# Boundary of the in-order scheduled region in the kernel's tail (last FFN2 output tile, final norm)

A Trainium2 kernel in Tile, reviewed for correctness before it was run.

## The reference

~~~python
import jax, jax.numpy as jnp
from jax import lax
import numpy as np
D_MODEL = 1024
BATCH = 1
SEQ = 512
DEPTH = 1
N_HEADS = 8
HEAD_DIM = 64
D_ATT = N_HEADS * HEAD_DIM
IDX_HEADS = 8
IDX_DIM = 32
TOPK_MAX = 256
Q_BLOCK = 128
D_RNN = 1024
RNN_BLOCKS = 16
RNN_BW = D_RNN // RNN_BLOCKS
CONV_W = 4
LRU_C = 8.0
D_FF = 2816
EPS = 1e-6
SPLITS = (D_ATT, HEAD_DIM, HEAD_DIM, IDX_HEADS * IDX_DIM, IDX_DIM, IDX_HEADS,
          D_RNN, D_RNN, D_MODEL, D_MODEL)
N_IN = sum(SPLITS)
kernel_name = "hybrid_dsa_rglru_macaron"
def rmsnorm(x, g):
    x32 = x.astype(jnp.float32)
    y = x32 * lax.rsqrt(jnp.mean(x32 * x32, axis=-1, keepdims=True) + EPS)
    return (y * g.astype(jnp.float32)).astype(x.dtype)
def swiglu(x, w_gate, w_up, w_down):
    return (jax.nn.silu(x @ w_gate) * (x @ w_up)) @ w_down
def split_columns(z):
    offsets = [int(o) for o in np.cumsum(SPLITS)[:-1]]
    return jnp.split(z, offsets, axis=-1)
def causal_dwconv(x, w, b):
    c = x.shape[-1]
    y = lax.conv_general_dilated(
        x, w[:, None, :], window_strides=(1,), padding=[(CONV_W - 1, 0)],
        dimension_numbers=("NWC", "WIO", "NWC"), feature_group_count=c)
    return y + b
def block_diag_linear(x, w, b):
    bsz, s, _ = x.shape
    xb = x.reshape(bsz, s, RNN_BLOCKS, RNN_BW)
    return jnp.einsum("bsni,nij->bsnj", xb, w).reshape(bsz, s, D_RNN) + b
def rg_lru(x, w_a, b_a, w_x, b_x, lam):
    r = jax.nn.sigmoid(block_diag_linear(x, w_a, b_a).astype(jnp.float32))
    i = jax.nn.sigmoid(block_diag_linear(x, w_x, b_x).astype(jnp.float32))
    log_a = -LRU_C * r * jax.nn.softplus(-lam.astype(jnp.float32))
    a = jnp.exp(log_a)
    u = jnp.sqrt(-jnp.expm1(2.0 * log_a)) * i * x.astype(jnp.float32)
    def combine(left, right):
        a1, b1 = left
        a2, b2 = right
        return a1 * a2, a2 * b1 + b2
    _, h = lax.associative_scan(combine, (a, u), axis=1)
    return h.astype(x.dtype)
def dsa_attention(q, k, v, qi, ki, wi):
    bsz, s = k.shape[0], k.shape[1]
    topk = min(TOPK_MAX, s // 4)
    nb = s // Q_BLOCK
    key_pos = jnp.arange(s)
    def to_blocks(t):
        return jnp.moveaxis(t.reshape((bsz, nb, Q_BLOCK) + t.shape[2:]), 1, 0)
    def one_block(args):
        q_b, qi_b, wi_b, start = args
        q_pos = start + jnp.arange(Q_BLOCK)
        causal = key_pos[None, :] <= q_pos[:, None]
        logits = jnp.einsum("bqhd,bsd->bqhs", qi_b.astype(jnp.float32),
                            ki.astype(jnp.float32)) * (IDX_DIM ** -0.5)
        score = jnp.einsum("bqhs,bqh->bqs", jax.nn.relu(logits), wi_b.astype(jnp.float32))
        score = jnp.where(causal[None], score, -jnp.inf)
        _, idx = lax.top_k(score, topk)
        valid = idx <= q_pos[None, :, None]
        k_sel = jax.vmap(lambda kk, ii: kk[ii])(k, idx)
        v_sel = jax.vmap(lambda vv, ii: vv[ii])(v, idx)
        sc = jnp.einsum("bqhd,bqkd->bqhk", q_b, k_sel).astype(jnp.float32) * (HEAD_DIM ** -0.5)
        sc = jnp.where(valid[:, :, None, :], sc, -jnp.inf)
        p = jax.nn.softmax(sc, axis=-1)
        return jnp.einsum("bqhk,bqkd->bqhd", p.astype(v.dtype), v_sel)
    starts = jnp.arange(nb) * Q_BLOCK
    out = lax.map(one_block, (to_blocks(q), to_blocks(qi), to_blocks(wi), starts))
    return jnp.moveaxis(out, 0, 1).reshape(bsz, s, N_HEADS * HEAD_DIM)
def hybrid_mixer(h, w_in, conv_w, conv_b, rg_wa, rg_ba, rg_wx, rg_bx, rg_lam,
                 w_att_proj, w_rnn_proj, w_out):
    bsz, s, _ = h.shape
    z = h @ w_in
    q, k, v, qi, ki, wi, xr, gr, ga_logit, gr_logit = split_columns(z)
    att = dsa_attention(q.reshape(bsz, s, N_HEADS, HEAD_DIM), k, v,
                        qi.reshape(bsz, s, IDX_HEADS, IDX_DIM), ki,
                        wi * (IDX_HEADS ** -0.5))
    xr = causal_dwconv(xr, conv_w, conv_b)
    rnn = rg_lru(xr, rg_wa, rg_ba, rg_wx, rg_bx, rg_lam) * jax.nn.gelu(gr)
    merged = (jax.nn.sigmoid(ga_logit) * (att @ w_att_proj)
              + jax.nn.sigmoid(gr_logit) * (rnn @ w_rnn_proj))
    return merged @ w_out
def setup_inputs(seed: int = 0) -> dict:
    key = jax.random.key(seed)
    ks = jax.random.split(key, 24)
    f32 = jnp.float32
    def w(k, shape, fan_in):
        return jax.random.normal(k, shape, f32) * (fan_in ** -0.5)
    def gain(k, shape):
        return 1.0 + 0.01 * jax.random.normal(k, shape, f32)
    u = jax.random.uniform(ks[13], (DEPTH, D_RNN), f32, minval=0.9, maxval=0.999)
    a0 = u ** (1.0 / LRU_C)
    lam = jnp.log(a0) - jnp.log1p(-a0)
    return {
        "x": jax.random.normal(ks[0], (BATCH, SEQ, D_MODEL), f32),
        "ffn1_norm": gain(ks[1], (DEPTH, D_MODEL)),
        "ffn1_wg": w(ks[2], (DEPTH, D_MODEL, D_FF), D_MODEL),
        "ffn1_wu": w(ks[3], (DEPTH, D_MODEL, D_FF), D_MODEL),
        "ffn1_wd": w(ks[4], (DEPTH, D_FF, D_MODEL), D_FF),
        "mix_norm": gain(ks[5], (DEPTH, D_MODEL)),
        "w_in": w(ks[6], (DEPTH, D_MODEL, N_IN), D_MODEL),
        "conv_w": w(ks[7], (DEPTH, CONV_W, D_RNN), CONV_W),
        "conv_b": 0.01 * jax.random.normal(ks[8], (DEPTH, D_RNN), f32),
        "rg_wa": w(ks[9], (DEPTH, RNN_BLOCKS, RNN_BW, RNN_BW), RNN_BW),
        "rg_ba": 0.01 * jax.random.normal(ks[10], (DEPTH, D_RNN), f32),
        "rg_wx": w(ks[11], (DEPTH, RNN_BLOCKS, RNN_BW, RNN_BW), RNN_BW),
        "rg_bx": 0.01 * jax.random.normal(ks[12], (DEPTH, D_RNN), f32),
        "rg_lam": lam,
        "w_att_proj": w(ks[14], (DEPTH, D_ATT, D_MODEL), D_ATT),
        "w_rnn_proj": w(ks[15], (DEPTH, D_RNN, D_MODEL), D_RNN),
        "w_out": w(ks[16], (DEPTH, D_MODEL, D_MODEL), D_MODEL),
        "ffn2_norm": gain(ks[17], (DEPTH, D_MODEL)),
        "ffn2_wg": w(ks[18], (DEPTH, D_MODEL, D_FF), D_MODEL),
        "ffn2_wu": w(ks[19], (DEPTH, D_MODEL, D_FF), D_MODEL),
        "ffn2_wd": w(ks[20], (DEPTH, D_FF, D_MODEL), D_FF),
        "final_norm": gain(ks[21], (D_MODEL,)),
    }
def reference(x, ffn1_norm, ffn1_wg, ffn1_wu, ffn1_wd, mix_norm, w_in, conv_w, conv_b,
              rg_wa, rg_ba, rg_wx, rg_bx, rg_lam, w_att_proj, w_rnn_proj, w_out,
              ffn2_norm, ffn2_wg, ffn2_wu, ffn2_wd, final_norm):
    for l in range(DEPTH):
        x = x + 0.5 * swiglu(rmsnorm(x, ffn1_norm[l]), ffn1_wg[l], ffn1_wu[l], ffn1_wd[l])
        x = x + hybrid_mixer(rmsnorm(x, mix_norm[l]), w_in[l], conv_w[l], conv_b[l],
                             rg_wa[l], rg_ba[l], rg_wx[l], rg_bx[l], rg_lam[l],
                             w_att_proj[l], w_rnn_proj[l], w_out[l])
        x = x + 0.5 * swiglu(rmsnorm(x, ffn2_norm[l]), ffn2_wg[l], ffn2_wu[l], ffn2_wd[l])
    return rmsnorm(x, final_norm)
_drawn_inputs = setup_inputs
def setup_inputs(seed=0):
    import zlib
    import numpy as np
    out = dict(_drawn_inputs(seed))
    spreads = {}
    factors = {'ffn1_norm': 8.0,
     'mix_norm': 7.183,
     'conv_b': 12.101,
     'rg_ba': 64.0,
     'rg_bx': 64.0,
     'ffn2_norm': 55.463,
     'final_norm': 30.109}
    for name, (base, spread) in spreads.items():
        noise = np.random.default_rng([zlib.crc32(name.encode()), seed]).standard_normal(out[name].shape)
        drawn = base * np.exp(spread * noise) if base else spread * noise
        out[name] = __import__('jax').numpy.asarray(drawn.astype(out[name].dtype))
    for name, factor in factors.items():
        out[name] = (out[name] * factor).astype(out[name].dtype)
    return out
~~~

## The kernel before

This version passed the check below.

Parts that the change does not touch are left out, as marked.

~~~python
from contextlib import ExitStack
import numpy as np
import concourse.bass as bass
import concourse.tile as tile
from concourse import mybir
from concourse._compat import with_exitstack
from concourse.masks import make_identity
F32 = mybir.dt.float32
F32R = mybir.dt.float32r
AF = mybir.ActivationFunctionType
ALU = mybir.AluOpType
P = 128
S = 512
D = 1024
KD = D // P
DFF = 2816
KF = DFF // P
NH = 8
HD = 64
TOPK = 128
QB = 128
NQ = S // QB
EPS = 1e-6
NEG = -3.0e38
TAKEN = -3.4e38
SPLIT = -3.2e38
ENGINES = {mybir.EngineType.PE, mybir.EngineType.DVE, mybir.EngineType.Activation, mybir.EngineType.Pool, mybir.EngineType.SP}
CHUNKS = ((0, 7), (7, 14), (14, 22))
EARLY, LATE, SLACK, HEADS = 0.3, 1.0, 1.5, 4
AHEAD = 3
SLACKI = 2.5
GROUP = 2
AS = 3
SLOTS = 60
RAWS = 3
QLAG = 10.0
WARM = 8
HS = S // 2
LEAD = 4
APART = 10
DIRECT = 4
ORDER = """
# ... lines 43 to 47 left out
V_CW, V_CB, V_BA, V_BX, V_LAM = 32, 64, 72, 80, 88
NV = 96
class Plan:
    HOP = {"PE": 0.2, "DVE": 0.12, "ACT": 0.12, "POOL": 0.15, "SP": 0.0, "DMA": 0.0}
    SAME = 0.08
# ... lines 53 to 91 left out
    def drop(self, *tiles):
        for held in self.live.values():
            for t in tiles:
                if t.name in held:
                    held[t.name] = True
    def free(self, tag, bufs):
        held, now = self.live.setdefault(tag, {}), self.time["PE"]
# ... lines 99 to 101 left out
class Planned:
    TABLES = {"Exp": "exp", "Tanh": "exp", "Silu": "silu", "Sqrt": "sqrt", "Sigmoid": "sigmoid"}
# ... lines 104 to 145 left out
def hybrid_kernel(ctx, tc, xt, vec, w1u, w1d, wm, wki, wrg, watt, wrnn, wout, w2u, w2d, both):
# ... lines 147 to 150 left out
    V, A = plan.engine("DVE", nc.vector), plan.engine("ACT", nc.scalar)
    G, T = plan.engine("POOL", nc.gpsimd), plan.engine("PE", nc.tensor)
    Q = plan.engine("SP", nc.sync)
    const = ctx.enter_context(tc.tile_pool(name="const", bufs=1))
    resid = ctx.enter_context(tc.tile_pool(name="resid", bufs=1))
    big = ctx.enter_context(tc.tile_pool(name="big", bufs=SLOTS))
    ptp = ctx.enter_context(tc.tile_pool(name="ptp", bufs=1))
    raw = ctx.enter_context(tc.tile_pool(name="raw", bufs=RAWS))
    wsp = ctx.enter_context(tc.tile_pool(name="wsp", bufs=3))
    tmp = ctx.enter_context(tc.tile_pool(name="tmp", bufs=4))
    patt = ctx.enter_context(tc.tile_pool(name="patt", bufs=3))
    small = ctx.enter_context(tc.tile_pool(name="small", bufs=4))
    psp = ctx.enter_context(tc.tile_pool(name="psp", bufs=4, space=bass.MemoryType.PSUM))
# ... lines 164 to 169 left out
    def slot(dt=F32, name="s"):
        return plan.take("slot", big.tile([P, S], dt, tag="slot", name=nm(name)))
    def work(name="t", cols=S):
        return plan.take("tmp", tmp.tile([P, cols], F32, tag="tmp", name=nm(name)))
    def awork(name="a"):
        return patt.tile([P, S], F32, tag="att", name=nm(name))
    def psum(tag="mm"):
        return psp.tile([P, S], F32, tag=tag, name=nm(tag))
    def psaux():
        return psum("aux")
    vt = const.tile([P, NV], F32, name="vt")
    x = [resid.tile([P, S], F32, name=f"x{k}") for k in range(KD)]
    ident = const.tile([P, P], F32, name="ident")
    mean = const.tile([P, P], F32, name="mean")
    epst = const.tile([P, 1], F32, name="epst")
    acc = resid.tile([P, S], F32, name="acc")
    rstd = resid.tile([P, S], F32, name="rstd")
    def col(base, k):
        return vt[:, base + k:base + k + 1]
    WMAX = KD * P
    def wtiles(cols):
        r = raw.tile([P, WMAX], F32, tag="raw", name=nm("wr"))[:, :cols]
        h = wsp.tile([P, WMAX], F32R, tag="wh", name=nm("wh"))[:, :cols]
        l = wsp.tile([P, WMAX], F32R, tag="wl", name=nm("wl"))[:, :cols]
# ... lines 194 to 202 left out
    def mm3(ps, w, c, y, start, stop):
# ... lines 204 to 207 left out
        T.matmul(ps, l[:, c], yh, start=False, stop=stop)
    def gemm(ps, w, ys, ks, first=True, last=True, m=P, since=0, upto=None):
        n = len(ks)
        for i, k in list(enumerate(ks))[since:upto]:
# ... lines 212 to 220 left out
    def norm_sum(k):
        if k == 0:
            square(k, acc, A)
        else:
# ... lines 225 to 227 left out
            plan.drop(sq)
    def norm_tile(k, g, sums=True):
        if sums:
            norm_sum(k)
# ... lines 232 to 237 left out
    def norm_steps(*sums, blocks=range(NQ)):
# ... lines 239 to 246 left out
        sd = small.tile([P, NQ], F32, tag="st", name=nm("sd"))[:, :n]
        A.activation(sd, pc.rearrange("p (b c) -> p b c", c=QB)[:, :n, 0], AF.Sqrt, bias=epst)
        yield waits("DVE", sd)
        rs = small.tile([P, NQ], F32, tag="m8", name=nm("rs"))[:, :n]
# ... lines 251 to 261 left out
    def moving_operands(g):
        moving.update((n, []) for n in ("n11", "b21", "t2", "t1", "r", "q", "n22"))
        held = []
        for k in ("pth", "ptl"):
            t = ptp.tile([P, NQ * S], F32R, tag=k, name=nm("cm"))
# ... lines 267 to 311 left out
    def ffn_up(y, wu, n0, hs, g, waiting=(), given=()):
        H = KD // 2 * P
# ... lines 314 to 318 left out
        def fetch():
            if len(raws) < len(direct):
                r = raw.tile([P, WMAX], F32, tag="raw", name=nm("wr"))
                Q.dma_start(r, wu[direct[len(raws)]])
                raws.append(r)
        def prepare_direct():
            r = raws[len(split_)]
            h, l = (wsp.tile([P, WMAX], F32R, tag=t, name=nm(t)) for t in ("wh", "wl"))
# ... lines 327 to 353 left out
        def load(w):
# ... lines 355 to 357 left out
            o.x = raw.tile([P, WMAX], F32, tag="raw", name=nm("wr"))
# ... lines 359 to 375 left out
        def prepare(i):
            p, w = stream[i]
            o = ws[w]
            if i % 2 == 0:
                units.append([wsp.tile([P, WMAX], F32R, tag=t, name=nm(t)) for t in ("wh", "wl")])
# ... lines 381 to 518 left out
    for _ in range(WARM):
        T.matmul(idle_ps[:, :P], mean, mean, start=True, stop=True)
    WS = [wtiles(KD * P) for _ in range(3)]
    WP = [psum() for _ in range(3)]
# ... lines 523 to 525 left out
    warm = small.tile([P, 1], F32, tag="st", name="warm")
    A.activation(warm, epst, AF.Silu)
    CH = 2
# ... lines 529 to 535 left out
    AH = [ptp.tile([P, NQ * S], F32, tag=k, name=nm("ahead")) for k in ("pth", "ptl")]
    AH = [t[:, i * WMAX:(i + 1) * WMAX] for t in AH for i in range(2)]
    for r, src in zip(AH, (w1u[1, 1], w1u[2, 0], w1u[2, 1], w1u[3, 0])):
        Q.dma_start(r, src)
    def given(r):
        h, l = (wsp.tile([P, WMAX], F32R, tag=t, name=nm(t)) for t in ("wh", "wl"))
# ... lines 542 to 560 left out
    cc = const.tile([P, 8], F32, name="cc")
# ... lines 562 to 603 left out
    def due(item, slack=None):
        if item[0] is None:
            return True
        which, tiles, na, nt, ns, key, nm, nw = item[0]
        now = plan.time["PE"]
# ... lines 609 to 619 left out
    def advance(items, item):
        try:
            item[0] = next(item[1])
            return True
        except StopIteration:
            items.remove(item)
            return False
    found = []
    def masks():
# ... lines 629 to 635 left out
        for n in range(len(steps) + 4):
# ... lines 637 to 665 left out
            if n < len(steps):
# ... lines 667 to 669 left out
                pl = pls[qb, h] = aux()
                T.matmul(pl[:, :nk], QI[h][:, qb * QB:(qb + 1) * QB], KI[:, :nk], start=True, stop=True)
                if n == len(steps) - 1:
                    plan.drop(KI)
                    ready.add("index")
    def top_keys():
        for _ in range(1, NQ):
# ... lines 677 to 681 left out
            for r in range(TOPK // 8):
                m8 = small.tile([P, 8], F32, tag="m8", name=nm("m8"))
# ... lines 684 to 689 left out
    def head(qb, half, j, out, before):
# ... lines 691 to 695 left out
        KH, KL = KV
        vvv = VV[0].rearrange("p (b c) -> p b c", c=P)
        yield waits("PE", QS[h], KL, aux=1)
        sc = aux()
        T.matmul(sc[:, :nw], QS[h][:, qs], KH[:, :nw], start=True, stop=False)
        T.matmul(sc[:, :nw], QS[h][:, qs], KL[:, :nw], start=False, stop=True)
        yield waits("DVE", sc, am, att=1)
        pm = att("pm")
        st = small.tile([P, 4], F32, tag="st", name=nm("st"))
# ... lines 705 to 725 left out
        if not out:
            out["n"] = 0
            for k in ("pth", "ptl"):
                out[k] = ptp.tile([P, NQ * S], F32R, tag=k, name=nm(k)).rearrange("p (b c) -> p b c", c=S)
# ... lines 730 to 759 left out
    def tick():
        for item in list(follow):
            while due(item) and advance(follow, item):
                pass
        moved = True
        while moved:
            moved = False
# ... lines 767 to 850 left out
    wi = const.tile([P, NQ * 8], F32, name="wi")
    KI = slot(F32R, "KI")
    QI = []
    for k in ("pth", "ptl"):
        q = ptp.tile([P, NQ * S], F32R, tag=k, name=nm("QI"))
        QI.extend(q[:, j * S:(j + 1) * S] for j in range(4))
    KV, VV, QS = [], [], []
    gates, ATT, rnn, hrec, RN, SGR, SGA, M, MS, y2 = [], [], [], [], [], [], [], [], [], []
    YN = []
# ... lines 860 to 914 left out
    def key_value(ps):
# ... lines 916 to 920 left out
        KH, KL = slot(F32R, "KH"), slot(F32R, "KL")
# ... lines 922 to 956 left out
    def recurrent(t):
        def then(ps):
# ... lines 959 to 975 left out
            for b in range(2):
                pgs.append(main())
                mm3(pgs[b], w, slice(b * P, (b + 1) * P), (xh, xl), True, True)
            plan.drop(w[0], xh, xl)
            yield waits("ACT", *pgs, slots=2)
# ... lines 981 to 992 left out
            gates.clear()
            for _, r, _ in group[:-1]:
                A.activation(r, r, AF.Sigmoid)
            ths = []
            for t_, r, _ in group:
                yield waits("ACT", r, slots=1, tmps=1)
                c = cc[:, t_:t_ + 1]
                th = slot(F32, "th")
                A.activation(th, r, AF.Tanh, scale=c)
                A.activation(r, r, AF.Exp, scale=c)
                a2 = work("a2")
                A.activation(a2, r, AF.Square)
                yield waits("DVE", a2)
                V.scalar_tensor_tensor(th, a2, 1.0, th, op0=ALU.add, op1=ALU.mult)
                plan.drop(a2)
                ths.append(th)
            yield waits("ACT", th)
            for th in ths:
                A.activation(th, th, AF.Sqrt, scale=-1.0)
            for th, (_, r, i) in zip(ths, group):
                yield waits("DVE", i, th)
                V.scalar_tensor_tensor(i, i, 0.5, th, op0=ALU.mult, op1=ALU.mult)
                V.tensor_tensor_scan(th, r, i, 0.0, ALU.mult, ALU.add)
                plan.drop(r, i)
                hrec.append(th)
        return then
    GK, GC = (2 / np.pi) ** 0.5, 0.044715
    def gelu_gate(t):
        def then(ps):
            yield waits("ACT", ps, slots=1, tmps=1)
            ge, gu = slot(F32, "ge"), work("gu")
            A.activation(gu, ps, AF.Square)
            A.activation(ge, ps, AF.Copy)
            plan.drop(ps)
            yield waits("DVE", ge)
            V.scalar_tensor_tensor(gu, gu, 1 / GC, ge, op0=ALU.add, op1=ALU.mult)
            yield waits("ACT", gu)
            A.activation(gu, gu, AF.Tanh, scale=GK * GC)
            yield waits("DVE", gu)
            V.scalar_tensor_tensor(ge, gu, 1.0, ge, op0=ALU.add, op1=ALU.mult)
            plan.drop(gu)
            while len(hrec) <= t:
                yield waits("SP")
            yield waits("DVE", hrec[t])
            V.scalar_tensor_tensor(ge, ge, 0.5, hrec[t], op0=ALU.mult, op1=ALU.mult)
            plan.drop(hrec[t])
            rnn.append(ge)
            if t < KD - 1:
                return
            for ge in rnn:
                yield waits("ACT", ge, slots=2)
                rh, rl = slot(F32R, "rh"), slot(F32R, "rl")
                A.activation(rh, ge, AF.Copy)
                yield waits("DVE", rh)
                V.tensor_sub(rl, ge, f(rh))
                plan.drop(ge)
                RN.append((rh, rl))
        return then
    def merge_gate(SG, early=False):
        def then(ps):
            yield waits("DVE" if early else "ACT", ps, slots=1, **({"key": "norm"} if early else {}))
            sg = slot(F32, "sg")
            SG.append(sg)
            if early:
                V.tensor_mul(sg, ps, rstd)
                yield waits("ACT", sg)
                A.activation(sg, sg, AF.Tanh, scale=0.5)
            else:
                A.activation(sg, ps, AF.Tanh, scale=0.5)
            plan.drop(ps)
        return then
    def merge_rnn(ps):
        m = SGR.pop(0)
        yield waits("DVE", m)
        V.scalar_tensor_tensor(m, m, 1.0, ps, op0=ALU.add, op1=ALU.mult)
        plan.drop(ps)
        M.append(m)
        if len(M) == KD:
            for r in RN:
                plan.drop(*r)
    def merge_att(ps):
        sg = SGA.pop(0)
        yield waits("DVE", sg)
        V.scalar_tensor_tensor(sg, sg, 1.0, ps, op0=ALU.add, op1=ALU.mult)
        plan.drop(ps)
        m = M.pop(0)
        V.tensor_add(sg, sg, m)
        plan.drop(m)
        yield waits("ACT", sg, slots=2)
        mh, ml = slot(F32R, "mh"), slot(F32R, "ml")
        A.activation(mh, sg, AF.Copy)
        yield waits("DVE", mh)
        V.tensor_sub(ml, sg, f(mh))
        plan.drop(sg)
        MS.append((mh, ml))
    def output(t):
        def then(ps):
            V.scalar_tensor_tensor(x[t], ps, 0.5, x[t], op0=ALU.mult, op1=ALU.add)
            plan.drop(ps)
            yield waits("ACT", x[t], slots=2, tmps=1)
            y2.append(norm_tile(t, V_G2))
        return then
    class Late:
        def __init__(self, got):
            self.got = got
        def __getitem__(self, k):
            while len(self.got()) <= k:
                idle()
            return self.got()[k]
    AT = []
    def split_attention():
        while active or todo:
            yield waits("SP")
        for at in ATT:
            yield waits("ACT", at, slots=2)
            h, l = slot(F32R, "ath"), slot(F32R, "atl")
            A.activation(h, at, AF.Copy)
            yield waits("DVE", h)
            V.tensor_sub(l, at, f(h))
            plan.drop(at)
            AT.append((h, l))
    yn = Late(lambda: YN)
    kinds = {
        "i": lambda t: (wm[5 + t], KD, y, index_query(t)),
        "k": lambda t: (wki, KD, y, index_key, 40),
        "v": lambda t: (wm[4], KD, y, key_value),
        "e": lambda t: (wm[31 + t], KD, y, merge_gate(SGR, True)),
        "q": lambda t: (wm[t], KD, yn, query(t)),
        "x": lambda t: (wm[7 + t], KD, yn, recurrent(t)),
        "g": lambda t: (wm[15 + t], KD, yn, gelu_gate(t)),
        "r": lambda t: (wm[31 + t], KD, yn, merge_gate(SGR)),
        "a": lambda t: (wm[23 + t], KD, yn, merge_gate(SGA)),
        "R": lambda t: (wrnn[t], KD, Late(lambda: RN), merge_rnn),
        "A": lambda t: (watt[t], 4, Late(lambda: AT), merge_att),
        "O": lambda t: (wout[t], KD, Late(lambda: MS), output(t)),
    }
    order = ORDER.split()
    for job in order:
        dense(*kinds[job[0]](int(job[1:])))
    order = dict((job, n) for n, job in enumerate(order))
    jobs[0] += (normalize,)
    jobs[order["R1"]] += (split_attention,)
    for t in range(KD):
        jobs[max(0, order[f"x{t}"] - AHEAD)] += (lambda t=t: gate_weights(t),)
    lasts[max(n for job, n in order.items() if job[0] in "ikve")] = y
    lasts[max(n for job, n in order.items() if job[0] in "qxgra")] = YN
    with tc.manual_schedule(engines=ENGINES):
        run_jobs()
    hs = []
    ffn_up(y2, w2u, 0, hs, V_G2)
    def done(n):
        sq = acc if n == 0 else work("sq")
        square(n, sq, A)
        if n:
            V.tensor_add(acc, acc, sq)
        A.activation(x[n], x[n], AF.Copy, scale=col(V_GF, n))
    ffn_down(hs, w2d, done, KD - 1)
    n, e = KD - 1, x[KD - 1]
    po, ws = psum(), []
    for a, b in CHUNKS:
        ws += [(wload(w2d[n, :, a * P:b * P], (b - a) * P), i) for i in range(b - a)]
    for k in range(APART):
        w, i = ws[k]
        mm3(po, w, slice(i * P, (i + 1) * P), hs[k], k == 0, k == APART - 1)
    V.scalar_tensor_tensor(e, po, 0.5, e, op0=ALU.mult, op1=ALU.add)
    last, scaled = work("last"), work("eg")
    steps = norm_steps(acc, last, blocks=(0, 1))
    next(steps)
    pc = psaux()
    for j in range(2):
        T.matmul(pc[:, j * QB:(j + 1) * QB], acc[:, (2 + j) * QB:(3 + j) * QB], mean, start=j == 0, stop=False)
    pos = [psum()[:, :HS] for _ in range(2)]
    def products(h, a, b):
        for k in range(a, b):
            w, i = ws[k]
            mm3(pos[h], w, slice(i * P, (i + 1) * P), [t[:, (lo, hi)[h]] for t in hs[k]], k == APART, k == KF - 1)
    def squares(c, ps):
        V.scalar_tensor_tensor(e[:, c], ps, 0.5, e[:, c], op0=ALU.mult, op1=ALU.add)
        V.tensor_mul(last[:, c], e[:, c], e[:, c])
    def finish(k):
        if k % 2 or k == 0:
            o.append(slot(F32, "o"))
        oc = o[-1].rearrange("p (k c) -> p k c", k=2)
        dst = oc[:, 1 - k % 2, :]
        if k < KD - 1:
            V.tensor_mul(dst, x[k][:, lo], rstd[:, lo])
        else:
            V.scalar_tensor_tensor(dst, x[k][:, lo], col(V_GF, k), rstd[:, lo], op0=ALU.mult, op1=ALU.mult)
        if k in (0, KD - 1):
            Q.dma_start(out[k], dst)
        elif k % 2 == 0:
            Q.dma_start(out[k - 1:k + 1].rearrange("k p c -> p k c"), oc)
    turned = {}
    def turn(k, j, src):
        if k % 4 == 0:
            turned[j, k // 4] = psum(("mm", "aux")[j == 1 and k == 4])
        T.transpose(turned[j, k // 4][:, k % 4 * QB:(k % 4 + 1) * QB], src[:, (2 + j) * QB:(3 + j) * QB], ident)
    o = []
    with tc.manual_schedule(engines=ENGINES):
        products(0, APART, KF)
    if True:
        squares(lo, pos[0])
        products(1, APART, APART + 3)
        for _ in range(3):
            next(steps)
        products(1, APART + 3, APART + 5)
        norm_rest(steps)
        products(1, APART + 5, KF)
        for k in range(KD - 3):
            finish(k)
        squares(hi, pos[1])
        A.activation(scaled[:, hi], e[:, hi], AF.Copy, scale=col(V_GF, n))
        for k, j in [(k, j) for j in range(2) for k in range(KD - 1)]:
            if (k, j) == (3, 1):
                for i in range(2):
                    T.matmul(pc[:, i * QB:(i + 1) * QB], last[:, (2 + i) * QB:(3 + i) * QB], mean, start=False, stop=i == 1)
            turn(k, j, x[k])
        for j in range(2):
            turn(n, j, scaled)
        sd, rs = (small.tile([P, NQ], F32, tag=t, name=nm("sd"))[:, :2] for t in ("st", "m8"))
        A.activation(sd, pc.rearrange("p (b c) -> p b c", c=QB)[:, :2, 0], AF.Sqrt, bias=epst)
        V.reciprocal(rs, sd)
        ot = [slot(F32, "ot") for _ in range(4)]
        for j in range(2):
            V.tensor_scalar(ot[2 * j], turned[j, 0], rs[:, j:j + 1], None, op0=ALU.mult)
            A.activation(ot[2 * j + 1], turned[j, 1], AF.Copy, scale=rs[:, j:j + 1])
            for i in range(2):
                Q.dma_start(turned_out[j, :, i * S:(i + 1) * S], ot[2 * j + i])
        for k in range(KD - 3, KD):
            finish(k)
def _tiles(w, kt, m=P):
    k, n = w.shape
    return w.reshape(kt, P, n // m, m).transpose(2, 1, 0, 3).reshape(n // m, P, kt * m)
def _cols(v):
    return v.reshape(-1, KD, P).transpose(2, 0, 1).reshape(P, -1)
def _layout(i):
    up = lambda g, u: np.stack([_tiles(g[0], KD), _tiles(u[0], KD)], axis=1)
    down = lambda d: _tiles(d[0], KF)
    w = i["w_in"][0]
    rg = np.zeros((KD, 2, 64, 2, 2, 64), np.float32)
    for n, g in enumerate(("rg_wa", "rg_wx")):
        for b in range(2):
            rg[:, b, :, n, b] = i[g][0].reshape(KD, 2, 64, 64)[:, b]
    rg = rg.reshape(KD, P, 2 * P)
    vec = np.concatenate(
        [_cols(i[n]) for n in ("ffn1_norm", "mix_norm", "ffn2_norm", "final_norm")]
        + [_cols(i["conv_w"][0]), _cols(i["conv_b"][0]), _cols(i["rg_ba"][0]), _cols(i["rg_bx"][0]), _cols(i["rg_lam"][0])], axis=1)
    return {
        "xt": i["x"][0].T.reshape(KD, P, S),
        "vec": vec,
        "w1u": up(i["ffn1_wg"], i["ffn1_wu"]),
        "w1d": down(i["ffn1_wd"]),
        "wm": _tiles(np.concatenate([w[:, :896], w[:, 936:]], axis=1), KD),
        "wki": _tiles(w[:, 896:936], KD, 40)[0],
        "wrg": rg,
        "watt": _tiles(i["w_att_proj"][0], 4),
        "wrnn": _tiles(i["w_rnn_proj"][0], KD),
        "wout": _tiles(i["w_out"][0], KD),
        "w2u": up(i["ffn2_wg"], i["ffn2_wu"]),
        "w2d": down(i["ffn2_wd"]),
    }
def kernel(**inputs):
    import concourse.bacc as bacc
    from concourse.bass_utils import run_bass_kernel_spmd as run
    arrays = {k: np.ascontiguousarray(v) for k, v in _layout({k: np.asarray(v) for k, v in inputs.items()}).items()}
    nc = bacc.Bacc("TRN2", target_bir_lowering=False, num_devices=1)
    args = [nc.dram_tensor(k, v.shape, mybir.dt.from_np(v.dtype), kind="ExternalInput").ap() for k, v in arrays.items()]
    args.append(nc.dram_tensor("out", (2, D * S // 2), F32, kind="ExternalOutput").ap())
    with tile.TileContext(nc) as tc:
        hybrid_kernel(tc, *args)
    r = run(nc, [arrays], core_ids=[0])
    first, second = r.results[0]["out"].reshape(2, D * S // 2)
    return np.concatenate([first.reshape(D, HS).T, second.reshape(HS, D)])[None]
~~~

## The change

The last output tile of the second FFN is computed in two column halves, so that the final norm of the first half overlaps the matmuls of the second. The change extends the manually scheduled region. It now also holds the residual add and squares of the low half and the first three weight blocks of the high half. This fixes the order of those steps among themselves on each engine. The rest of the tail stays with the automatic scheduler.

~~~diff
--- before.py
+++ after.py
@@ -1189,11 +1189,11 @@
         T.transpose(turned[j, k // 4][:, k % 4 * QB:(k % 4 + 1) * QB], src[:, (2 + j) * QB:(3 + j) * QB], ident)
     o = []
     with tc.manual_schedule(engines=ENGINES):
         products(0, APART, KF)
-    if True:
         squares(lo, pos[0])
         products(1, APART, APART + 3)
+    if True:
         for _ in range(3):
             next(steps)
         products(1, APART + 3, APART + 5)
         norm_rest(steps)
~~~

## The check

The check is the build for the chip, then a run in the instruction-level simulator with its race detector on. The run must end, and the outputs must be finite and agree with the reference within bounds. The ways it can end:

A. it passes
B. a data race: two accesses to the same memory (SBUF, PSUM or DRAM) that nothing orders, a PSUM bank conflict among them
C. a semaphore race: a wait that different increments can meet, or an increment or clear that is not ordered with a wait and can change what the wait sees
D. deadlock or hang: instructions wait on each other for ever, whether the build finds the cycle, the simulator stops, or the run times out
E. NaN or inf turns up in an output or on the way
F. wrong values: finite, but they differ from the reference by more than the check allows
G. a read of memory that was never written or still holds another tile's data, or an access out of bounds
H. the build refuses the kernel: no space, an operand or instruction that the hardware rules do not allow, or a check of the builder such as low-precision accumulation
I. the chip stops the program with an error

## The review, before the run

The statements and their program order are unchanged. Only `squares(lo, pos[0])` and `products(1, APART, APART + 3)` move from automatic to in-order scheduling. The arithmetic is therefore identical, and the open questions are ordering, slots and dependencies.

**PE order inside the block.** The first half issues k = 10..21, which is 12 `mm3` calls of three matmuls each, or 36 matmuls into `pos[0]`. Then k = 10..12 adds 9 matmuls into `pos[1]`. The second group does not depend on `squares`, so PE does not wait for VectorE between them. The remaining high-half blocks, 13–14 and 15–21, follow outside the block. They accumulate into the same tile, so tracked dependencies and PE order keep them behind the first three. The start flag is `k == APART` and the stop flag is `k == KF - 1`, each once per half.

**PSUM.** `pos` holds two separate `psum()` tiles, each padded to its own bank. VectorE reading `pos[0]` while PE writes `pos[1]` is therefore no bank conflict. The read of `pos[0]` depends on its last matmul. Tag `mm` has four buffers, and the order of first writes is still `po`, `pos[0]`, `pos[1]`, then the `turned` tiles. The first three fit with one to spare. Later `turned` tiles wait for `po` and `pos[0]`, whose readers come earlier in the code.

**VectorE order.** `e[:, lo]` needs the earlier `V.scalar_tensor_tensor(e, po, ...)`, which precedes the block. `last` takes its `tmp` slot at `V.tensor_mul(last[:, c], ...)`. That tag has four buffers, and the earlier `sq` tiles are released by adds that do not depend on this block. `scaled` is first written later, as before. The `lo` columns of `last` are written before the later `steps` read them. The `hi` columns are written by `squares(hi, ...)` before the `pc` matmuls read them.

**Open accumulations.** `next(steps)` and the two `pc` matmuls start their groups before the block. Their `aux` tiles do not share a bank with `pos`. They are closed after the block, exactly as before.

**Weight tiles: the place to trust least.** The line is `ws += [(wload(w2d[n, :, a * P:b * P], (b - a) * P), i) for i in range(b - a)]`. Its intent is three chunks, and `wsp` has three buffers per tag, so all three stay resident for both halves.

Read literally, the comprehension calls `wload` once per block, 7 + 7 + 8 = 22 times, and the body of `wload` is not shown. If each call took a fresh tile pair, blocks 10, 11 and 12 would hold all three slots until the high half used them. Block 13 of the low half would then need a slot freed by block 10 of the high half, which the new block places after low-half block 21. That is a cycle, and the build would report a deadlock. The old version could escape it only if high-half matmuls were allowed to slip into the manual region.

Evidence against this reading comes from the tail's structure. The 3/2/rest split of `products(1, ...)` around `next(steps)` and `norm_rest(steps)` makes sense only if both halves read resident chunks. Finishing all of the low half first also needs that. With 22 loads of up to [128, 1024] fp32, the halves would interleave and the overlap would be lost. With three resident chunks, no load depends on anything in the block, so the in-order chain always advances.

**Synchronisation.** The scheduling mode fixes order and does not remove dependency tracking. The whole mixer already runs under `tc.manual_schedule(engines=ENGINES)` on all engines. No hand-written semaphore is involved, and DMA output stays outside the block.

**Numerics and bounds.** The slices `lo`/`hi`, the dtypes and every instruction are the same as in the passing version. No new uninitialised read appears.

The slot cycle is the only serious route to failure, and it needs an uncached `wload`.

A 73%, B 3%, C 1%, D 19%, E 0.5%, F 1%, G 1%, H 1%, I 0.5%

Forecast: A

## The result

The version deadlocked.

~~~text
DeadlockException: Deadlock detected!
Tile wh_1910_10865 (needed by I-10868, InstActivation from kernel.py::143) is waiting for a slot of tag 'wh' of pool 'wsp' (bufs=3); all of that tag's slots are held by wh_1901_10847, wh_1904_10853, wh_1907_10859.
Tile wr_1918_10882 (needed by I-10885, InstDMACopy from kernel.py::133) is waiting for a slot of tag 'raw' of pool 'raw' (bufs=3); all of that tag's slots are held by wr_1909_10864, wr_1912_10870, wr_1915_10876.
If the tiles on a line above must be live at the same time, raise bufs= for their tag or give some of them another tag.
  line 1261, in kernel: with tile.TileContext(nc) as tc:
~~~

## The repair

A later version passed the same check. Against the failing version:

~~~diff
--- before.py
+++ after.py
@@ -1185,20 +1185,20 @@
     turned = {}
     def turn(k, j, src):
         if k % 4 == 0:
             turned[j, k // 4] = psum(("mm", "aux")[j == 1 and k == 4])
         T.transpose(turned[j, k // 4][:, k % 4 * QB:(k % 4 + 1) * QB], src[:, (2 + j) * QB:(3 + j) * QB], ident)
     o = []
     with tc.manual_schedule(engines=ENGINES):
         products(0, APART, KF)
         squares(lo, pos[0])
+    if True:
         products(1, APART, APART + 3)
-    if True:
         for _ in range(3):
             next(steps)
         products(1, APART + 3, APART + 5)
         norm_rest(steps)
         products(1, APART + 5, KF)
         for k in range(KD - 3):
             finish(k)
         squares(hi, pos[1])
         A.activation(scaled[:, hi], e[:, hi], AF.Copy, scale=col(V_GF, n))
~~~

## Why

The fault is moving `products(1, APART, APART + 3)` into the `with tc.manual_schedule(engines=ENGINES):` block behind `products(0, APART, KF)`. The weight tiles have only three slots per tag, and the new order needs more of them live at once.

**Where the tiles come from.** The loads are traced first, in `ws += [(wload(w2d[n, :, a * P:b * P], (b - a) * P), i) for i in range(b - a)]`. Read literally, this calls `wload` 7 + 7 + 8 = 22 times. `wtiles` draws a raw, a `wh` and a `wl` tile per call, and `wsp` has `bufs=3`.

The message fits one fresh set per call. The `wh` names step by 3 (1901, 1904, 1907, 1910) and the `wr` names likewise (1909, 1912, 1915, 1918). The second numbers step by 6 throughout, which is room for three tiles and three instructions per load and nothing between loads. With `wr_1900` implied by `wh_1901`, that makes seven loads back to back. Three cached chunks could not give that in the tail.

**The cycle.** Blocks 0 to 9 are read once, into `po`. Blocks 10 to 21 are read twice, by the low half and by the high half. In code order:

1. The loads of blocks 10, 11 and 12, then of block 13, and so on.
2. The low-half matmuls of blocks 10 to 21, in the manual block.
3. The high-half matmuls of blocks 10 to 12, in the same block in the failing version.

The low half of 10, 11 and 12 runs, but those tiles must stay for step 3. Block 13 then needs a slot. The slot is freed only by step 3, which the fixed PE order puts behind the low half of block 13, and that needs block 13's tile.

This is the first line of the message: the waiter `wh_1910` is the next load after its three holders. That the holders are blocks 10 to 12 is inferred from this reasoning; the message does not count loads from the start of the comprehension. The second line follows from the first. `wr_1909` belongs to the stuck load `wh_1910`, so the raw tiles behind it cannot be split and freed, and the DMA into `wr_1918` finds none.

**Why the version before passed.** There only the low half was in the block. With uncached loads the same slots had to be freed, so high-half matmuls traced outside must have been placed among the low-half ones. A manual block therefore fixes the order of its own instructions and does not shut others out.

**The repair.** It moves `products(1, APART, APART + 3)` back out, and the `if True:` line only follows that move. This cures the cycle, because the high half of block 10 may again run before the low half of block 13. `squares(lo, pos[0])` stays inside and the version passes, so that move was harmless. No statement in the code fixes the interleaving; the scheduler has to find it.

**More slots.** The message suggests raising `bufs`. Blocks 13 to 21 would be held too, since their high half accumulates into `pos[1]` after block 10's start. That makes 12 live blocks, or 12 × 2 × 4 KiB = 96 KiB per partition against 24 now. The pools shown already take at least 206 KiB, against roughly 208 KiB usable by the Trainium skill's "SBUF — State Buffer", so this would not fit (not run).

**Not settled.** The body of `wload` is left out, and so are the absolute block numbers of the named tiles.

## On a chip

The build stops, so no program reaches a chip. The cycle is a real one under this order and three slots: semaphores emitted for it could never be satisfied, and the Trainium skill's "Debugging Trainium Hangs" lists unsatisfiable waits among the causes of a hang (not run).

## The review in hindsight

The review worked out the exact mechanism: blocks 10, 11 and 12 hold all three slots, and block 13 of the low half needs one that only the high half of block 10 frees. It gave this 19% and chose A.

The step that went wrong is: "The 3/2/rest split of `products(1, ...)` around `next(steps)` and `norm_rest(steps)` makes sense only if both halves read resident chunks." This inferred a cache from what the code seemed meant for. The split also makes sense when high-half matmuls slip forward. "Finishing all of the low half first also needs that" assumed that the earlier version finished the low half first, although its high half stood outside the block. The review had itself named that escape one paragraph before.

The hidden body of `wload` left a cache possible, so certainty was not to be had. What could be read favoured the cycle. The call stands inside the comprehension and is evaluated for each `i`, and `wtiles` takes new tiles with new names on every call. The 7 + 7 + 8 count against `bufs=3` then decides, with only the line that moved into the block to explain.

The rest of the review, on PSUM banks, accumulation order and `squares(lo, ...)`, agrees with the repair, which keeps `squares` in the block.

## What to carry to other kernels

When a statement moves into an in-order region, list each rotating tile whose last reader moves with it. Count how many tiles of its tag are live before the first release that the fixed order allows, and compare that with `bufs`. A passing version may owe its slots to later readers that were scheduled early, and fixing the order takes that away. Count tiles by how often the allocating call is evaluated, not by how many distinct pieces of data it loads.
